# A change to a kernel

A Trainium2 kernel in Tile for eight cores. Each change is traced through the code before it is run; then its result is given, and at the end why.

## The inputs

From the reference program:

~~~python
D_MODEL = 1024
BATCH = 1
SEQ = 1024
DEPTH = 2
CHUNK = 64
Q_BLOCK = 128
RMS_EPS = 1e-6
ROPE_BASE = 10000.0
RET_HEADS = 8
RET_QK_DIM = D_MODEL // RET_HEADS
RET_V_DIM = 2 * RET_QK_DIM
RET_QK_WIDTH = RET_HEADS * RET_QK_DIM
RET_WIDTH = RET_HEADS * RET_V_DIM
RET_IN = 2 * RET_QK_WIDTH + 2 * RET_WIDTH
MLA_HEADS = 8
MLA_NOPE = 128
MLA_ROPE = 64
MLA_V = 128
MLA_WIDTH = MLA_HEADS * MLA_V
Q_LORA = 384
KV_LORA = 256
MLA_IN = Q_LORA + MLA_WIDTH
kernel_name = 'yoco_retention_mla_sandwich'
_drawn_inputs = setup_float32
def setup_float32(seed: int = 0) -> dict:
    key = jax.random.key(0)
    ks = jax.random.split(key, 20)
    n_a = DEPTH // 2
    n_b = DEPTH - n_a
    f32 = jnp.float32
    def w(k, shape, fan_in):
        return jax.random.normal(k, shape, f32) * (fan_in ** -0.5)
    def gain(k, shape):
        return 1.0 + 0.02 * jax.random.normal(k, shape, f32)
    return {
        'x': jax.random.normal(ks[0], (BATCH, SEQ, D_MODEL), f32),
        'g_pre_a': gain(ks[1], (n_a, D_MODEL)),
        'w_in_a': w(ks[2], (n_a, D_MODEL, RET_IN), D_MODEL),
        'gn_gain_a': gain(ks[3], (n_a, RET_WIDTH)),
        'w_out_a': w(ks[4], (n_a, RET_WIDTH, D_MODEL), RET_WIDTH),
        'g_post_a': gain(ks[5], (n_a, D_MODEL)),
        'g_kv': gain(ks[6], (D_MODEL,)),
        'w_kv_a': w(ks[7], (D_MODEL, KV_LORA + MLA_ROPE), D_MODEL),
        'g_kv_lat': gain(ks[8], (KV_LORA,)),
        'w_uk': w(ks[9], (KV_LORA, MLA_HEADS * MLA_NOPE), KV_LORA),
        'w_uv': w(ks[10], (KV_LORA, MLA_WIDTH), KV_LORA),
        'g_pre_b': gain(ks[11], (n_b, D_MODEL)),
        'w_in_b': w(ks[12], (n_b, D_MODEL, MLA_IN), D_MODEL),
        'g_q_lat': gain(ks[13], (n_b, Q_LORA)),
        'w_uq': w(ks[14], (n_b, Q_LORA, MLA_HEADS * (MLA_NOPE + MLA_ROPE)), Q_LORA),
        'w_out_b': w(ks[15], (n_b, MLA_WIDTH, D_MODEL), MLA_WIDTH),
        'g_post_b': gain(ks[16], (n_b, D_MODEL)),
    }
def setup_float32(seed=0):
    import zlib
    import numpy as np
    out = dict(_drawn_inputs(seed))
    spreads = {}
    factors = {'gn_gain_a': 3.107,
     'g_post_a': 2.823,
     'g_kv': 3.754,
     'g_kv_lat': 3.33,
     'g_pre_b': 3.41,
     'g_q_lat': 5.023,
     'g_post_b': 4.973}
    for name, (base, spread) in spreads.items():
        noise = np.random.default_rng([zlib.crc32(name.encode()), seed]).standard_normal(out[name].shape)
        drawn = base * np.exp(spread * noise) if base else spread * noise
        out[name] = __import__('jax').numpy.asarray(drawn.astype(out[name].dtype))
    for name, factor in factors.items():
        out[name] = (out[name] * factor).astype(out[name].dtype)
    return out
def setup_inputs():
    return {k: jnp.asarray(v).astype(jnp.bfloat16) for k, v in setup_float32(0).items()}
~~~

## The kernel

This version passes the check below. Parts that the changes do not touch are left out, as marked.

~~~python
import numpy as np
import ml_dtypes
import concourse.bass as bass
from concourse import mybir
from concourse.kernels.custom_comms.mesh import (
    tile_mesh_alltoall_device,
)
from concourse.libnrt import (
    PhysicalAddress,
    get_dma_mask_from_physical,
    logical_to_physical_core_id,
)
F32 = mybir.dt.float32
BF = mybir.dt.bfloat16
F16 = mybir.dt.float16
ALU = mybir.AluOpType
ACT = mybir.ActivationFunctionType
AX = mybir.AxisListType
GROUPS = [list(range(8))]
EPS = 1e-6
def input_shard_spec():
    return {}
def _tables():
    S, P = 1024, 128
# ... lines 25 to 51 left out
    def phys(lg, node):
        return logical_to_physical_core_id(lg, node, trn_type="TRN2")
# ... lines 54 to 72 left out
def kernel(tc, ins, outs):
# ... lines 74 to 76 left out
    NPC = percore.shape[2]
# ... lines 78 to 90 left out
    xo = wp.tile([128, 1024], BF, name="xo")
    xs = [wp.tile([128, 1024], BF, name=f"x{j}", tag=f"x{j}") for j in range(2)]
    xg = wp.tile([96, 1024], BF, name="xg", tag="x2")
    cstt = wp.tile([128, 256], BF, name="cstt")
    ident, mask = cstt[:, 0:128], cstt[:, 128:256]
    idh = wp.tile([128, 128], F16, name="idh")
    pc = wp.tile([128, NPC], F32, name="pc")
    psc = wp.tile([128, 8], F32, name="psc")
    rtt = wp.tile([128, 8, 2, 64], F16, name="rtt")
    gpa = wp.tile([128, 8], BF, name="gpa")
    wraw = [wp.tile([128, 4, 768], BF, name=f"wraw{k}", tag=f"wr{k}") for k in range(2)]
    def load_win(a, n):
        rows = wia[a * 128:(a + n) * 128, :].rearrange("(k p) c -> p k c", p=128)
        if n == 1:
            for lo, nb, b0, c in ((256, 3, 1, 256), (0, 6, 0, 128)):
                nc.sync.dma_start(
                    out=wraw[a // 4][:, a % 4, lo:lo + 2 * c].rearrange("p (b c) -> p b c", b=2),
                    in_=rows.rearrange("p k (b c) -> p (k b) c", b=nb)[:, b0:b0 + 2, bass.ds(pid * c, c)])
        else:
            for lo, src, c in ((256, 2048, 256), (512, 4096, 256), (0, 0, 128), (128, 1024, 128)):
                nc.sync.dma_start(out=wraw[a // 4][:, a % 4:a % 4 + n, lo:lo + c], in_=rows[:, :, src:src + 8 * c][:, :, bass.ds(pid * c, c)])
    def load_x(j, eng=nc.sync):
        eng.dma_start(out=xs[j][:], in_=x2[j * 128:(j + 1) * 128, :])
    nc.scalar.dma_start(out=cstt[:], in_=d_cst[:, :])
    load_x(0, nc.scalar)
    g8 = wp.tile([8, 128], BF, name="g8")
# ... lines 117 to 124 left out
    nc.sync.dma_start(out=pc[:], in_=d_pc[bass.ds(pid, 1)].squeeze(0))
    nc.sync.dma_start(out=xo[:], in_=x2[bass.ds(pid * 128, 128), :])
    gng = wp.tile([128, 2], BF, name="gng")
    gkv = wp.tile([128, 8], BF, name="gkv")
    gpb = wp.tile([128, 8], BF, name="gpb")
    gql = wp.tile([128, 3], BF, name="gql")
    gkl = wp.tile([128, 2], BF, name="gkl")
    gpoa = wp.tile([128, 1024], BF, name="gpoa")
    gpob = wp.tile([128, 1024], BF, name="gpob")
# ... lines 134 to 136 left out
    def dq(**kw):
        todo.append(kw)
# ... lines 139 to 141 left out
    wka = wp.tile([128, 8, 320], BF, name="wka")
    dq(out=wka[:], in_=ins["w_kv_a"].rearrange("(k p) c -> p k c", p=128))
    wib3 = ins["w_in_b"][0].rearrange("(k p) c -> p k c", p=128)
    wibq = wp.tile([128, 8, 384], BF, name="wibq")
    dq(out=wibq[:], in_=wib3[:, :, 0:384])
    wuq = wp.tile([128, 3, 8, 192], BF, name="wuq")
    dq(out=wuq[:], in_=ins["w_uq"][0].rearrange("(k p) (h c) -> p k h c", p=128, h=8))
    woa = [xp.tile([128, 4, 1024], BF, name=f"woa{k}") for k in range(4)]
# ... lines 150 to 155 left out
    wibg = wp.tile([128, 8, 1024], BF, name="wibg")
    wuk, wuv, wob = [], [], []
    def late_loads():
        for nm, lst, base in (("w_uk", wuk, 0), ("w_uv", wuv, 1)):
            t = wp.tile([128, 2, 1024], BF, name=nm, tag=f"wr{base}")
            nc.sync.dma_start(out=t[:], in_=ins[nm].rearrange("(a p) c -> p a c", p=128))
            lst.extend([t[:, 0, :], t[:, 1, :]])
    def later_loads(after):
        for a in range(2):
            hold(nc.sync.dma_start(out=wibg[:, 4 * a:4 * a + 4, :], in_=wib3[:, 4 * a:4 * a + 4, 384:1408]), after)
        for h in range(8):
            t = wp.tile([128, 1024], BF, name=f"wob{h}", tag=f"x{h}")
            d = nc.sync.dma_start(out=t[:], in_=ins["w_out_b"][0][h * 128:(h + 1) * 128, :])
            hold(d, after)
            wob.append(t)
        d = nc.sync.dma_start(out=gpob[:], in_=ins["g_post_b"][0:1, :].to_broadcast([128, 1024]))
        hold(d, after)
    def hold(d, after):
        tc.add_manual_dep(d.ins, after.ins.name, mybir.DependencyInfo(mybir.DependencyClass.Sync, mybir.DependencyReason.DATA), reason="load after exchange")
    neghalf = wp.tile([128, 8], F32, name="neghalf")
    nc.gpsimd.memset(neghalf[:], -0.5)
    s4s = {}
    for tag in "az":
        s4s[tag] = wp.tile([128, 3, 5], F32, name="s4" + tag)
        nc.gpsimd.memset(s4s[tag][:, 0, 4:5], EPS)
    def rsqrt(o, i):
        return nc.gpsimd.tensor_tensor(out=o, in0=i, in1=neghalf[:, 0:1], op=ALU.pow)
    def rsqrt_of(o, i, c, tag, op=ALU.add, after=None):
        m = sp.tile([128, 1], F32, name="m" + tag)
        if op == ALU.add and not isinstance(c, float):
            i = nc.gpsimd.tensor_tensor(out=m[:], in0=i, in1=c, op=op)
        else:
            i = nc.gpsimd.tensor_scalar(out=m[:], in0=i, scalar1=c, scalar2=None, op0=op)
        if after is not None:
            hold(i, after)
        return rsqrt(o, m[:])
    gnf = wp.tile([128, 2], F32, name="gnf")
    r8 = wp.tile([128, 8], F32, name="r8")
    sq8 = wp.tile([128, 8], F32, name="sq8")
    sk8 = wp.tile([128, 8], F32, name="sk8")
    rh8 = wp.tile([128, 8], F32, name="rh8")
    ss8 = wp.tile([128, 8], F32, name="ss8")
    ms8 = wp.tile([128, 8], F32, name="ms8")
    ms4 = wp.tile([128, 8], F32, name="ms4")
    def stats(j0, j1):
        c = slice(j0, j1)
        for j in range(j0, j1):
            junk = ap_.tile([128, 1024], BF, name="junk", bufs=1)
            nc.scalar.activation(out=junk[:], in_=xs[j][:], func=ACT.Square, accum_out=ss8[:, j:j + 1])
        nc.vector.tensor_scalar(out=ms8[:, c], in0=ss8[:, c], scalar1=1.0 / 1024, scalar2=EPS, op0=ALU.mult, op1=ALU.add)
        xg_i["pow"] = nc.gpsimd.tensor_tensor(out=r8[:, c], in0=ms8[:, c], in1=neghalf[:, c], op=ALU.pow)
        nc.vector.tensor_scalar(out=sq8[:, c], in0=r8[:, c], scalar1=psc[:, 0:1], scalar2=None, op0=ALU.mult)
        nc.vector.tensor_scalar(out=sk8[:, c], in0=r8[:, c], scalar1=psc[:, 1:2], scalar2=None, op0=ALU.mult)
        nc.vector.tensor_scalar(out=ms4[:, c], in0=ms8[:, c], scalar1=4.0, scalar2=None, op0=ALU.mult)
        nc.vector.tensor_scalar(out=rh8[:, c], in0=r8[:, c], scalar1=0.5, scalar2=None, op0=ALU.mult)
    xTs = wp.tile([128, 3, 16, 2, 8], F16, name="xTs", tag="x3")
    yin = wp.tile([128, 8, 256], F16, name="yin")
    xTg = [xp.tile([128, 8, 256], F16, name=f"xTg{m}") for m in range(2)] + [yin]
    xg_i = {}
    def exchange_x():
        jg = ap_.tile([96, 1024], BF, name="junk", bufs=1)
        sg = sp.tile([96, 1], F32, name="sg")
        nc.scalar.activation(out=jg[:], in_=xg[:], func=ACT.Square, scale=1.0 / 32, accum_out=sg[:])
        mg = sp.tile([96, 1], F32, name="mg")
        xg_i["mean"] = nc.vector.tensor_scalar(out=mg[:], in0=sg[:], scalar1=EPS, scalar2=None, op0=ALU.add)
        rg = sp.tile([96, 1], F32, name="rg")
        i = nc.gpsimd.tensor_tensor(out=rg[:], in0=mg[:], in1=neghalf[0:96, 0:1], op=ALU.pow)
        dg = ap_.tile([96, 96], F16, name="dgx", bufs=1)
        xg_i["diag"] = nc.vector.tensor_scalar(out=dg[:], in0=ident[0:96, 0:96], scalar1=rg[:], scalar2=None, op0=ALU.mult)
# ... lines 225 to 229 left out
    def transpose_xg(after):
        dg = xg_i["scale"]
        for hf in range(2):
            p = bank([128, 4, 6, 16], F32, "xgp", "DF"[hf])
            for k in range(4):
                kk = 4 * hf + k
                mm = nc.tensor.matmul(p[:, k].rearrange("p j i -> p (j i)"), lhsT=xg[:, kk * 128:(kk + 1) * 128], rhs=dg[:], start=True, stop=True)
                hold(mm, after)
            for m in range(3):
                xg_i[hf, m] = nc.scalar.copy(out=xTs[:, m, :, :, 4 * hf:4 * hf + 4], in_=p[:, :, 2 * m:2 * m + 2, :].rearrange("p k j i -> p i j k"))
        return mm
    def send_x():
        flat = [t[:] for t in xTg]
        with tc.collective(replica_groups=GROUPS, shared_outs=flat, sems=3) as cc:
            incs = []
            for m in range(3):
                incs.append(cc.remote_dma_broadcast_einops(flat[m], xTs[:, m].rearrange("p i j k -> p (i j k)"), remote_sem=cc.sems[m], repeat="R p f -> S p R f"))
            for m in range(3):
                cc.wait_inc(cc.sems[m], incs[m], acquire=[flat[m]])
    def rest_loads(after):
        with nc.allow_non_contiguous_dma(reason="gains by partition"):
            for kw in todo:
                hold(nc.sync.dma_start(**kw), after)
    win = [xp.tile([128, 768], F16, name=f"win{k}") for k in range(8)]
    ysend = wp.tile([128, 8, 256], F16, name="ysend")
    ps_cm = tc.psum_pool(name="ps", bufs=1)
    pp = ps_cm.__enter__()
    BUFS = {"A": 2, "B": 1, "C": 2, "D": 1, "E": 1, "F": 1}
    def bank(shape, dt, name, tag):
        return pp.tile(shape, dt, name=name, tag=tag, bufs=BUFS[tag])
    if True:
        LAG = 4
        xT, pqk, pvg, ev, Rs = {}, {}, {}, {}, {}
        def transposes(j):
            p = bank([128, 8, 128], BF, "xTp", "C")
            for k in range(8):
                mm = nc.tensor.transpose(p[:, k, :], xs[j][:, k * 128:(k + 1) * 128], ident)
            xT[j] = xp.tile([128, 8, 128], BF, name=f"xT{j % 4}", tag=f"xT{j % 4}")
            (nc.scalar.copy if j else nc.vector.tensor_copy)(out=xT[j][:], in_=p[:])
            return mm
        def alloc(j):
            pqk[j] = bank([128, 256], F32, "pqk", "E" if j == 1 else "B")
            pvg[j] = bank([128, 512], F32, "pvg", "A")
        pe_last, pe_hold = [], []
        def pe2(mm):
            for a in pe_hold:
                hold(mm, a)
            return mm
        def pe(mm):
            if pe_last:
                hold(mm, pe_last.pop())
            return mm
        def xk(j, k):
            return xT[j][:, k, :] if j < 2 else xTg[j // 2 - 1][:].rearrange("p r (i j k) -> p (r i) j k", j=2, k=8)[:, :, j % 2, k]
        def project(j, k, part):
            if part >= 2:
                c = slice(256 * (part - 2), 256 * (part - 1))
                return pe(nc.tensor.matmul(pvg[j][:, c], lhsT=xk(j, k), rhs=win[k][:, 256 * (part - 1):256 * part], start=(k == 0), stop=(k == 7)))
            if part == 0:
                return pe(nc.tensor.matmul(pqk[j][:], lhsT=xk(j, k), rhs=win[k][:, 0:256], start=(k == 0), stop=(k == 7)))
            return pe(nc.tensor.matmul(pvg[j][:], lhsT=xk(j, k), rhs=win[k][:, 256:768], start=(k == 0), stop=(k == 7)))
        qrs, key = {}, {}
        def evac(j):
            if j < 2:
                evac_vg(j)
                evac_qk(j)
            else:
                evac_qk(j)
                evac_vg(j)
        def evac_qk(j):
            qk = ap_.tile([128, 2, 2, 64], F16, name="qk")
            if j < 2:
                for a, sc8 in enumerate((sq8, sk8)):
                    nc.vector.tensor_scalar(out=qk[:, a].rearrange("p a b -> p (a b)"), in0=pqk[j][:, a * 128:(a + 1) * 128], scalar1=sc8[:, j:j + 1], scalar2=None, op0=ALU.mult)
                return evac_rope(j, qk)
            nc.scalar.activation(out=qk[:, 0].rearrange("p a b -> p (a b)"), in_=pqk[j][:, 0:128], func=ACT.Copy, scale=sq8[:, j:j + 1])
            nc.scalar.activation(out=qk[:, 1].rearrange("p a b -> p (a b)"), in_=pqk[j][:, 128:256], func=ACT.Copy, scale=sk8[:, j:j + 1])
            evac_rope(j, qk)
        def evac_vg(j):
            v = ap_.tile([128, 256], F16, name="v", bufs=4)
            nc.scalar.activation(out=v[:], in_=pvg[j][:, 0:256], func=ACT.Copy, scale=r8[:, j:j + 1])
            th = ap_.tile([128, 256], F16, name="th")
            nc.scalar.activation(out=th[:], in_=pvg[j][:, 256:512], func=ACT.Tanh, scale=rh8[:, j:j + 1])
            u = ap_.tile([128, 256], F32, name="u", bufs=4)
            nc.vector.scalar_tensor_tensor(out=u[:], in0=th[:], scalar=1.0, in1=pvg[j][:, 256:512], op0=ALU.add, op1=ALU.mult)
            ev[j] = (v, u)
        def evac_rope(j, qk):
            t1 = ap_.tile([128, 2, 2, 64], F16, name="t1")
            t2 = ap_.tile([128, 2, 2, 64], F16, name="t2")
            qr = ap_.tile([128, 2, 2, 64], F16, name="qr", bufs=4)
            cosb = rtt[:, j, 0:1, :].to_broadcast([128, 4, 64])
            sinb = rtt[:, j, 1:2, :].to_broadcast([128, 4, 64])
            f4 = "p a b c -> p (a b) c"
            nc.vector.tensor_tensor(out=t1[:].rearrange(f4), in0=qk[:].rearrange(f4), in1=cosb, op=ALU.mult)
            nc.vector.tensor_tensor(out=t2[:].rearrange(f4), in0=qk[:].rearrange(f4), in1=sinb, op=ALU.mult)
            nc.vector.tensor_tensor(out=qr[:, :, 0], in0=t1[:, :, 0], in1=t2[:, :, 1], op=ALU.subtract)
            key["qr", j] = nc.vector.tensor_tensor(out=qr[:, :, 1], in0=t1[:, :, 1], in1=t2[:, :, 0], op=ALU.add)
            qrs[j] = qr
        ph = {}
        def phase1(j):
            qr = qrs[j]
            qkTp = bank([128, 2, 128], F16, "qkTp", "C")
            for a in range(2):
                mm = nc.tensor.transpose(qkTp[:, a, :], qr[:, a].rearrange("p a b -> p (a b)"), idh[:])
                if a == 0:
                    pe(mm)
            qkT = ap_.tile([128, 2, 128], F16, name="qkT")
            key["qkT", j] = (nc.scalar.copy if j >= 5 else nc.vector.tensor_copy)(out=qkT[:], in_=qkTp[:])
            ph[j] = qkT
            return mm
        def phase1b(j):
# ... lines 341 to 344 left out
            if j < 7:
                R = bank([128, 256], F32, "R", "F")
# ... lines 347 to 349 left out
                Rs[j + 1] = ap_.tile([128, 256], F16, name="Rsb")
                nc.scalar.activation(out=Rs[j + 1][:], in_=R[:], func=ACT.Copy, scale=psc[:, 2:3])
            PT = ap_.tile([128, 128], F16, name="PT")
# ... lines 353 to 355 left out
        def phase2(j):
            v, u = ev[j]
            qkT, PT = ph[j]
            O = bank([128, 256], F32, "O", "A" if j == 6 else "E")
# ... lines 360 to 362 left out
            st = sp.tile([128, 6], F32, name="st")
            key["bn", j] = nc.vector.bn_stats(out=st[:], in_=O[:])
            mv = sp.tile([128, 2], F32, name="mv")
            nc.vector.bn_aggr(out=mv[:], in_=st[:])
            if j < 7:
                ve = sp.tile([128, 2], F32, name="ve")
                rs = sp.tile([128, 2], F32, name="rs")
                key["vr"] = ve, rs
            ve, rs = key["vr"]
            col = slice(j // 7, j // 7 + 1)
            key["ve", j] = nc.vector.tensor_scalar(out=ve[:, col], in0=mv[:, 1:2], scalar1=EPS, scalar2=ms4[:, j:j + 1], op0=ALU.add, op1=ALU.mult)
            if j == 7:
                nc.gpsimd.tensor_tensor(out=rs[:], in0=ve[:], in1=neghalf[:, 0:2], op=ALU.pow)
            elif j < 6:
                pw = rsqrt(rs[:, 0:1], ve[:, 0:1])
            rs = rs[:, col]
            def fold(eng, i):
                w_, g_ = ((wka, gkv), (wibq, gpb))[i // 8]
                k = i % 8
                return eng.tensor_scalar(out=w_[:].bitcast(F16)[:, k, :], in0=w_[:, k, :], scalar1=g_[:, k:k + 1], scalar2=None, op0=ALU.mult)
            if 1 <= j < 5:
                for i in range(3):
                    hold(fold(nc.gpsimd, 4 * (j - 1) + i) if j < 4 or i < 2 else fold(nc.vector, 14), pw)
                hold(fold(nc.vector, 4 * (j - 1) + 3), pw)
            z1 = ap_.tile([128, 256], F32, name="z1")
# ... lines 388 to 390 left out
        def phase3(j):
            z1, rs = ph[j]
            z = ap_.tile([128, 256], F16, name="z")
# ... lines 394 to 407 left out
        aq = xp.tile([128, 384], F32, name="aq")
        ak = xp.tile([128, 320], F32, name="ak")
        sx = sp.tile([128, 1], F32, name="sx")
        xoT = wp.tile([128, 8, 128], BF, name="xoT", tag="x4")
        def x_transposes(after):
            p = bank([128, 8, 128], BF, "xoTp", "C")
            for k in range(8):
                mm = nc.tensor.transpose(p[:, k, :], xo[:, k * 128:(k + 1) * 128], ident)
                hold(mm, after)
            hold(nc.scalar.copy(out=xoT[:], in_=p[:]), after)
            junk = ap_.tile([128, 1024], BF, name="junk", bufs=1)
            hold(nc.scalar.activation(out=junk[:], in_=xo[:], func=ACT.Square, accum_out=sx[:]), after)
        zs = {}
        xmm = [(n, wl, acc, k) for n, wl, acc in ((320, wla, ak), (384, wlb, aq)) for k in range(8)]
        xps = {}
        def x_part(count, after):
            for i in range(count):
                n, wl, acc, k = xmm.pop(0)
                if k == 0:
                    xps[n] = bank([128, n], F32, "pa", "F" if n == 320 else "D")
                mm = nc.tensor.matmul(xps[n][:], lhsT=xoT[:, k, :], rhs=wl[:, k, :], start=(k == 0), stop=(k == 7))
                if i == 0:
                    hold(mm, after)
                xps["last"] = mm
                if k == 7:
                    hold(nc.scalar.copy(out=acc[:], in_=xps[n][:]), zs[7])
        wqr = wp.tile([128, 3, 8, 128], BF, name="wqr")
        warm = wp.tile([128, 512], BF, name="warm")
        nc.vector.memset(warm[:], 0.0)
        pwarm = bank([128, 512], F32, "pwarm", "F")
        def warmers(n, after=None, w=512):
            pwarm = bank([128, 512], F32, "pwarm", "F")
            for i in range(n):
                mm = nc.tensor.matmul(pwarm[:, 0:w], lhsT=warm[:, 0:128], rhs=warm[:, 0:w], start=True, stop=True)
                if i == 0 and after is not None:
                    hold(mm, after)
# ... lines 444 to 453 left out
        alloc(0)
        alloc(1)
        for k in range(8 + LAG):
            if k < 8:
                i = nc.vector.tensor_scalar(out=win[k][:], in0=wraw[k // 4][:, k % 4, :], scalar1=gpa[:, k:k + 1], scalar2=None, op0=ALU.mult)
                if k > 0:
                    hold(i, xg_i["diag"])
                if k == 3:
                    for hf in range(2):
                        hold(xg_i[hf, 0], i)
            for j, kk in ((0, k), (1, k if k < 4 else k - LAG)):
                if kk < 8 and (j == 0 or k < 4 or kk >= 4):
                    project(j, kk, 1)
                    mm = project(j, kk, 0)
            if k < 3:
                warmers(2, mm, 256)
            if k == 5:
                for hf in range(2):
                    for m in (1, 2):
                        hold(xg_i[hf, m], mm)
            if k == 7:
                evac(0)
        send_x()
        def late(j):
            if j == 3:
                late_loads()
                for a in range(3):
                    hold(nc.vector.tensor_copy(out=wqr[:, a, :, 0:64], in_=wuq[:, a, :, 128:192]), O_mm)
                    hold(nc.vector.tensor_copy(out=wqr[:, a, :, 64:96], in_=wuq[:, a, :, 160:192]), O_mm)
                    hold(nc.vector.tensor_copy(out=wqr[:, a, :, 96:128], in_=wuq[:, a, :, 128:160]), O_mm)
            if j == 2:
                x_transposes(O_mm)
        def proj(j, part):
            for k in range(8):
                mm = project(j, k, part)
            return mm
        alloc(2)
        for j in range(2):
            evac(j + 1)
            pe_last.append(mm)
            pe_last.append(proj(j + 2, 1))
            if j == 0:
                rest_loads(pe_last[0])
            pe_last.append(phase1(j))
            mm = proj(j + 2, 0)
            pe_hold.append(mm)
            phase1b(j)
            O_mm = phase2(j)
            pe_hold.pop()
            if j == 0:
                hold(nc.vector.tensor_copy(out=gnf[:], in_=gng[:]), O_mm)
            if j > 0:
                phase3(j - 1)
            alloc(j + 3)
        for j in range(2, 5):
            phase1(j)
            evac(j + 1)
            if j > 2:
                alloc(j + 2)
            proj(j + 2, 1)
            phase1b(j)
            proj(j + 2, 0)
            O_mm = phase2(j)
            phase3(j - 1)
            late(j)
        phase1(5)
        evac(6)
        alloc(7)
        proj(7, 0)
        phase1b(5)
        proj(7, 2)
        evac_qk(7)
        phase2(5)
        phase1(6)
        phase3(4)
        proj(7, 3)
        phase1(7)
        phase1b(6)
        phase2(6)
        evac_vg(7)
        phase1b(7)
        phase3(5)
        last = phase2(7)
        phase3(6)
        mm7 = phase3(7)
        hold(key["bn", 6], key["PT", 7])
        hold(key["z1", 6], key["ve", 7])
        x_part(5, last)
        x_part(11, mm7)
        warmers(11, xps["last"], 256)
    tile_mesh_alltoall_device(tc, yin[:], ysend[:], replica_groups=GROUPS)
    gf = wp.tile([128, 5], F32, name="gf")
    hold(nc.vector.tensor_copy(out=gf[:, 0:3], in_=gql[:]), zs[7])
    hold(nc.vector.tensor_copy(out=gf[:, 3:5], in_=gkl[:]), zs[7])
    ones = wp.tile([128, 128], F16, name="ones")
    nc.gpsimd.memset(ones[:], 1.0)
    tT = xp.tile([128, 8, 128], F16, name="tT", tag="xT0")
    h1 = wp.tile([128, 1024], F16, name="h1")
    def quarters(mm, gain, tag, each=None, total=None):
        s4 = s4s[tag]
        t = []
        for qd in range(4):
            c = slice(qd * 256, (qd + 1) * 256)
            py = bank([128, 256], F32, "py", "AABD"[qd])
            mm(py, c)
            tt = ap_.tile([128, 256], F16, name="tt" + tag, bufs=4)
            jk = ap_.tile([128, 512], BF, name="jk")
            def squares():
                nc.scalar.activation(out=jk[:, 0:256], in_=py[:], func=ACT.Square, scale=1.0 / 32, accum_out=s4[:, 0, qd:qd + 1])
            if each is None:
                squares()
            if each is None and qd == 3:
                total(s4)
            nc.vector.tensor_tensor(out=tt[:], in0=py[:], in1=gain[:, c], op=ALU.mult)
            if each is not None:
                squares()
            t.append(tt)
            if each is not None:
                each(qd, c, tt, s4)
        return t, s4
    def y_scale(s4, tag):
        s1 = sp.tile([128, 1], F32, name="s1" + tag)
        i = nc.vector.reduce_sum(out=s1[:], in_=s4[:, 0, :], axis=AX.X)
        if tag == "a":
            hold(last_jv[0], i)
        r2 = sp.tile([128, 1], F32, name="r" + tag)
        rsqrt(r2[:], s1[:])
        return r2
    def residual(t, r2, res, dst, after=None, qds=range(4)):
        for qd in qds:
            c = slice(qd * 256, (qd + 1) * 256)
            i = nc.vector.scalar_tensor_tensor(out=dst[:, c], in0=t[qd][:], scalar=r2[:], in1=res[:, c], op0=ALU.mult, op1=ALU.add)
            if after is not None:
                hold(i, after)
    wgh = wibg[:].bitcast(F16)
    def mm_a(py, c):
        for kt in range(16):
            mm = nc.tensor.matmul(py[:], lhsT=yin[:, kt // 2, (kt % 2) * 128:(kt % 2 + 1) * 128],
                                  rhs=woa[kt // 4][:, kt % 4, c], start=(kt == 0), stop=(kt == 15))
            if not wob:
                later_loads(mm)
    plq = bank([128, 384], F32, "plq", "E")
    plk = bank([128, 320], F32, "plk", "F")
    last_lat, last_jv = [], []
    def lat_part(qd, c, tt, s4):
        p = bank([128, 2, 128], F16, "tTp", "C")
        for a in range(2):
            nc.tensor.transpose(p[:, a, :], tt[:, a * 128:(a + 1) * 128], idh[:])
        k2 = slice(2 * qd, 2 * qd + 2)
        tT_i = nc.vector.tensor_copy(out=tT[:, k2, :], in_=p[:])
        for pl, wl in ((plq, wlb), (plk, wla)):
            for k in (2 * qd, 2 * qd + 1):
                last_lat.append(nc.tensor.matmul(pl[:], lhsT=tT[:, k, :], rhs=wl[:, k, :], start=(k == 0), stop=(k == 7)))
        jk = ap_.tile([128, 512], BF, name="jk")
        nc.scalar.activation(out=jk[:, 0:256], in_=tt[:], func=ACT.Square, scale=(EPS / 1024) ** 0.5, accum_out=s4[:, 1, qd:qd + 1])
        jv = ap_.tile([128, 256], BF, name="jv")
        last_jv[:] = [nc.vector.scalar_tensor_tensor(out=jv[:], in0=tt[:], scalar=2 * EPS / 1024, in1=xo[:, c], op0=ALU.mult, op1=ALU.mult, accum_out=s4[:, 2, qd:qd + 1])]
        for k, at, eng in GATE_FOLD:
            if at == qd:
                o, i, g = wgh[:, k, :], wibg[:, k, :], gpf[:, k:k + 1]
                if eng == "A":
                    nc.scalar.activation(out=o, in_=i, func=ACT.Copy, scale=g)
                else:
                    i = (nc.gpsimd if eng == "P" else nc.vector).tensor_scalar(out=o, in0=i, scalar1=g, scalar2=None, op0=ALU.mult)
                    if eng == "V":
                        hold(i, tT_i)
    GATE_FOLD = ((0, 0, "P"), (1, 0, "P"), (2, 1, "A"), (3, 1, "A"), (4, 2, "V"), (5, 2, "V"), (6, 2, "A"), (7, 2, "V"))
    gpf = wp.tile([128, 8], F32, name="gpf")
    nc.vector.tensor_copy(out=gpf[:], in_=gpb[:])
    t, s4 = quarters(mm_a, gpoa, "a", lat_part)
    r2 = y_scale(s4, "a")
    s1 = sp.tile([128, 2], F32, name="s12")
    s12_i = nc.vector.reduce_sum(out=s1[:], in_=s4[:, 1:3, 0:4], axis=AX.X)
    sxe = sp.tile([128, 1], F32, name="sxe")
    nc.vector.tensor_scalar(out=sxe[:], in0=sx[:], scalar1=EPS / 1024, scalar2=EPS * EPS, op0=ALU.mult, op1=ALU.add)
    lk = ap_.tile([128, 320], F16, name="lk", bufs=1)
    lq = ap_.tile([128, 384], F16, name="lq", bufs=1)
    lq_i = nc.vector.scalar_tensor_tensor(out=lq[:], in0=plq[:], scalar=r2[:], in1=aq[:], op0=ALU.mult, op1=ALU.add)
    hold(lq_i, s12_i)
    lk_i = nc.vector.scalar_tensor_tensor(out=lk[:], in0=plk[:], scalar=r2[:], in1=ak[:], op0=ALU.mult, op1=ALU.add)
    e1 = sp.tile([128, 1], F32, name="e1")
    nc.gpsimd.tensor_scalar(out=e1[:], in0=s1[:, 0:1], scalar1=r2[:], scalar2=s1[:, 1:2], op0=ALU.mult, op1=ALU.add)
    em = sp.tile([128, 1], F32, name="em")
    nc.gpsimd.tensor_scalar(out=em[:], in0=e1[:], scalar1=r2[:], scalar2=sxe[:], op0=ALU.mult, op1=ALU.add)
    def keep_warm(n, after):
        p = bank([128, 256], F32, "pwarm", "B")
        for i in range(n):
            mm = nc.tensor.matmul(p[:], lhsT=warm[:, 0:128], rhs=warm[:, 0:256], start=True, stop=True)
            if i == 0:
                hold(mm, after)
    lat = wp.tile([128, 6, 128], F16, name="lat")
    def norm_scale(src, n, tag):
        jk = ap_.tile([128, 512], BF, name="jk")
        s2 = sp.tile([128, 1], F32, name="s" + tag)
        nc.scalar.activation(out=jk[:, 0:n], in_=src, func=ACT.Square, scale=n ** -0.5, accum_out=s2[:])
        r = sp.tile([128, 1], F32, name="r" + tag)
        return r, rsqrt_of(r[:], s2[:], em[:], "v" + tag)
    last_dg = []
    def diag(r, tag, after=None):
        dg = ap_.tile([128, 128], F16, name="dg" + tag, bufs=1)
        i = nc.vector.tensor_scalar(out=dg[:], in0=idh[:], scalar1=r[:], scalar2=None, op0=ALU.mult)
        if after is not None:
            hold(i, after)
        last_dg[:] = [i]
        return dg
    def transposed(src, n, a0, g0, tag, dg=None, after=None):
        p = bank([128, n // 128, 128], F16 if dg is None else F32, "p" + tag, "C")
        for a in range(n // 128):
            if dg is None:
                mm = nc.tensor.transpose(p[:, a, :], src[:, a * 128:(a + 1) * 128], idh[:])
            else:
                mm = nc.tensor.matmul(p[:, a, :], lhsT=src[:, a * 128:(a + 1) * 128], rhs=dg[:], start=True, stop=True)
                hold(mm, after)
        if dg is None:
            i = nc.vector.tensor_tensor(out=lat[:, a0:a0 + n // 128, :], in0=p[:], in1=gf[:, g0:g0 + n // 128].unsqueeze(2).to_broadcast([128, n // 128, 128]), op=ALU.mult)
        else:
            for a in range(n // 128):
                i = nc.scalar.activation(out=lat[:, a0 + a, :], in_=p[:, a, :], func=ACT.Copy, scale=gf[:, g0 + a:g0 + a + 1])
        return mm, i
    keep_warm(3, last_lat[-1])
    keep_warm(4, last_lat[-1])
    rq, pwq = norm_scale(lq[:], 384, "q")
    mm, ev_k = transposed(lk[:, 0:256], 256, 0, 3, "k")
    rk, pwk = norm_scale(lk[:, 0:256], 256, "k")
    kr = ap_.tile([128, 64], F16, name="kr")
    a1 = ap_.tile([128, 64], F32, name="a1")
    a2 = ap_.tile([128, 64], F32, name="a2")
    hold(nc.vector.tensor_tensor(out=a1[:], in0=lk[:, 256:320], in1=pc[:, 128:192], op=ALU.mult), ev_k)
    hold(nc.vector.tensor_tensor(out=a2[:], in0=lk[:, 256:320], in1=pc[:, 192:256], op=ALU.mult), ev_k)
    nc.vector.tensor_tensor(out=kr[:, 0:32], in0=a1[:, 0:32], in1=a2[:, 32:64], op=ALU.subtract)
    nc.vector.tensor_tensor(out=kr[:, 32:64], in0=a1[:, 32:64], in1=a2[:, 0:32], op=ALU.add)
    r1 = sp.tile([128, 1], F32, name="r1")
    rsqrt_of(r1[:], em[:], 1.0 / EPS, "1", ALU.mult, pwk)
    xp_cm.__exit__(None, None, None)
    lp_cm = tc.sbuf_pool(name="lp", bufs=1, reuse_waits="tile")
    lp = lp_cm.__enter__()
    u2 = lp.tile([128, 8, 128], F16, name="u2")
    ks = lp.tile([128, 2, 8, 128], F16, name="ks")
    ki = lp.tile([128, 2, 8, 128], F16, name="ki")
    qst = lp.tile([128, 2, 8, 128], F16, name="qs")
    qit = lp.tile([128, 2, 8, 128], F16, name="qi")
    qs2, qi = [qst[:, a] for a in range(2)], [qit[:, a] for a in range(2)]
    vs = lp.tile([128, 8, 128], F16, name="vs")
    vi = lp.tile([128, 8, 128], F16, name="vi")
    os_ = lp.tile([128, 8, 128], F16, name="os_")
    oi = lp.tile([128, 8, 128], F16, name="oi")
    every = [t[:].rearrange("p r a n -> p (r a n)").bitcast(BF)[:, 0:1792].rearrange("p (r c) -> p r c", r=7) for t in (ks, qst, ki, qit)]
    dgq = diag(rq, "q", ev_k)
    dgk = diag(rk, "k", last_dg[0])
    pk = []
    for hf in range(2):
        pk.append(bank([128, 4, 128], F32, "pk", "A"))
        for h in range(4):
            for a in range(2):
                m = nc.tensor.matmul(pk[hf][:, h, :], lhsT=wuk[a][:, (hf * 4 + h) * 128:(hf * 4 + h + 1) * 128], rhs=lat[:, a, :], start=(a == 0), stop=(a == 1))
                if hf == 1:
                    hold(m, mm)
        mm = m
        if hf == 0:
            keep_warm(1, mm)
            mm, ev_lat = transposed(lq[:], 384, 3, 0, "q", dgq, mm)
    rbp = bank([128, 128], F32, "rb", "C")
    rb_mm = nc.tensor.matmul(rbp[:], lhsT=ones[:], rhs=dgk[:], start=True, stop=True)
    rbk = ap_.tile([128, 128], F32, name="rbk", bufs=1)
    rb_done = nc.vector.tensor_copy(out=rbk[:], in_=rbp[:])
    hold(rb_mm, mm)
    def v_part(hf, tag, after):
        pv = bank([128, 4, 128], F32, "pv", tag)
        for a in range(2):
            v_mm = nc.tensor.matmul(pv[:], lhsT=lat[:, a, :], rhs=wuv[a][:, hf * 512:(hf + 1) * 512], start=(a == 0), stop=(a == 1))
            hold(v_mm, after)
        vh = vs[:, hf * 4:hf * 4 + 4, :]
        if hf:
            return v_mm, nc.vector.tensor_scalar(out=vh, in0=pv[:], scalar1=rk[:], scalar2=None, op0=ALU.mult)
        return v_mm, nc.scalar.activation(out=vh, in_=pv[:], func=ACT.Copy, scale=rk[:])
    def k_evac(hf):
        h4 = slice(hf * 4, hf * 4 + 4)
        return nc.vector.tensor_tensor(out=ks[:, 0, h4, :], in0=pk[hf][:], in1=rbk[:].unsqueeze(1).to_broadcast([128, 4, 128]), op=ALU.mult)
    dr1 = diag(r1, "1", rb_done)
    for hf in range(2):
        k_ev = k_evac(hf)
    kr_copy = []
    def rotary():
        krp = bank([128, 128], F32, "krp", "C")
        for a in range(2):
            hold(nc.tensor.matmul(krp[a * 64:(a + 1) * 64, :], lhsT=kr[:], rhs=dr1[:], start=True, stop=True), qm)
        kr_copy.append(nc.scalar.copy(out=lat[:, 2, :], in_=krp[:]))
        i = nc.vector.tensor_copy(out=ks[:, 1], in_=lat[:, 2:3, :].to_broadcast([128, 8, 128]))
        hold(i, k_ev)
        return i
    for slot, tags, wt in ((1, "EB", wqr), (0, "FD", wuq)):
        for hf in range(2):
            h4 = slice(hf * 4, hf * 4 + 4)
            pq = bank([128, 4, 128], F32, "pq", tags[hf])
            for h in range(4):
                for a in range(3):
                    qm = nc.tensor.matmul(pq[:, h, :], lhsT=wt[:, a, hf * 4 + h, 0:128], rhs=lat[:, 3 + a, :], start=(a == 0), stop=(a == 2))
            if slot and hf == 0:
                kv_done = rotary()
            if slot:
                rope_i = nc.vector.tensor_tensor(out=qs2[1][:, h4], in0=pq[:], in1=pc[:, 256:384].unsqueeze(1).to_broadcast([128, 4, 128]), op=ALU.mult)
                hold(rope_i, kv_done)
            else:
                ev_q = nc.scalar.copy(out=qs2[0][:, h4], in_=pq[:])
    dr12 = ap_.tile([128, 128], F16, name="dr12", bufs=1)
    hold(nc.scalar.mul(dr12[:], dr1[:], r2[:]), kr_copy[0])
    hn = wp.tile([128, 8, 128], F16, name="hn")
    for hf in range(2):
        k4 = slice(hf * 4, hf * 4 + 4)
        hnp = bank([128, 4, 128], F32, "hnp", "C")
        for k in range(4):
            kk = hf * 4 + k
            hold(nc.tensor.matmul(hnp[:, k, :], lhsT=xo[:, kk * 128:(kk + 1) * 128], rhs=dr1[:], start=True, stop=False), qm)
            hn_mm = nc.tensor.matmul(hnp[:, k, :], lhsT=t[kk // 2][:, (kk % 2) * 128:(kk % 2 + 1) * 128], rhs=dr12[:], start=False, stop=True)
        hn_i = (nc.vector.tensor_copy if hf else nc.scalar.copy)(out=hn[:, k4], in_=hnp[:])
    residual(t, r2, xo, h1, hn_i, (0, 1))
    ra = (t, r2, xo, h1)
    v_mm, i = v_part(0, "A", hn_mm)
    v_mm, i = v_part(1, "A", hn_mm)
    pairs = [(ki[:, 0], ks[:, 0]), (ki[:, 1], ks[:, 1]), (qi[1], qs2[1]), (qi[0], qs2[0]), (vi[:], vs[:])]
    with tc.collective(replica_groups=GROUPS, shared_outs=[d for d, _ in pairs], sems=5) as cc:
        incs = [cc.remote_dma_broadcast_einops(d, a, remote_sem=sem, rearrange="R P S F -> S P R F") for (d, a), sem in zip(pairs, cc.sems)]
        for (d, _), sem, inc in zip(pairs, cc.sems, incs):
            cc.wait_inc(sem, inc, acquire=[d])
    def gate(h, tag, after):
        pg = bank([128, 128], F32, "pg", tag)
        for k in range(8):
            mm = nc.tensor.matmul(pg[:], lhsT=wgh[:, k, h * 128:(h + 1) * 128], rhs=hn[:, k, :], start=(k == 0), stop=(k == 7))
            if k == 0:
                hold(mm, after)
        th2 = ap_.tile([128, 128], F16, name="th2")
        nc.scalar.activation(out=th2[:], in_=pg[:], func=ACT.Tanh, scale=0.5)
        return nc.vector.scalar_tensor_tensor(out=u2[:, h], in0=th2[:], scalar=1.0, in1=pg[:], op0=ALU.add, op1=ALU.mult)
    SC = 192.0 ** -0.5
    negone = wp.tile([128, 1], F32, name="negone")
    nc.vector.memset(negone[:], -1.0)
    nb = no = 0
    sct, ptt = {}, {}
    def scores(j):
        nonlocal nb
        if j == 0:
            return scores01()
        blocks = []
        m2 = sp.tile([128, 2], F32, name="mx2")
        for b in range(0, j + 1, 4):
            e = min(b + 4, j + 1)
            sc = bank([128, 4, 128], F32, "sc", "ABAD"[nb % 4])
            nb += 1
            last = e == j + 1
            nc.tensor.matmul(sc[:, 0:e - b, :], lhsT=qi[0][:, j, :], rhs=ki[:, 0, b:e, :], start=True, stop=False)
            nc.tensor.matmul(sc[:, 0:e - b, :], lhsT=qi[1][:, j, :], rhs=ki[:, 1, b:e, :], start=False, stop=not last)
            if last:
                mm = nc.tensor.matmul(sc[:, j - b, :], lhsT=ident, rhs=mask, start=False, stop=True)
            nc.vector.reduce_max(out=m2[:, b // 4:b // 4 + 1], in_=sc[:, 0:e - b, :], axis=AX.XY)
            blocks.append((b, e, sc))
        nm = sp.tile([128, 1], F32, name="nm")
        if len(blocks) == 2:
            nc.vector.tensor_scalar(out=nm[:], in0=m2[:, 0:1], scalar1=m2[:, 1:2], scalar2=-SC, op0=ALU.max, op1=ALU.mult)
        else:
            nc.vector.tensor_scalar(out=nm[:], in0=m2[:, 0:1], scalar1=-SC, scalar2=None, op0=ALU.mult)
        sct[j] = (blocks, nm)
        return mm
    def scores01():
        nonlocal nb
        sc = bank([128, 4, 128], F32, "sc", "ABAD"[nb % 4])
        nb += 1
        m2 = sp.tile([128, 2], F32, name="mx2")
        for j, b in ((0, 0), (1, 1)):
            nc.tensor.matmul(sc[:, b:b + j + 1, :], lhsT=qi[0][:, j, :], rhs=ki[:, 0, 0:j + 1, :], start=True, stop=False)
            nc.tensor.matmul(sc[:, b:b + j + 1, :], lhsT=qi[1][:, j, :], rhs=ki[:, 1, 0:j + 1, :], start=False, stop=False)
            mm = nc.tensor.matmul(sc[:, b + j, :], lhsT=ident, rhs=mask, start=False, stop=True)
        for j, b in ((0, 0), (1, 1)):
            nc.vector.reduce_max(out=m2[:, j:j + 1], in_=sc[:, b:b + j + 1, :], axis=AX.XY)
        nm = sp.tile([128, 2], F32, name="nm2")
        nc.vector.tensor_scalar(out=nm[:], in0=m2[:], scalar1=-SC, scalar2=None, op0=ALU.mult)
        sct[0] = (sc, nm)
        return mm
    def softmax01():
        sc, nm = sct[0]
        sm = sp.tile([128, 2], F32, name="sm")
        Pt = ap_.tile([128, 8, 128], F16, name="Pt", bufs=3)
        ri = sp.tile([128, 2], F32, name="ri2")
        for j, b in ((0, 0), (1, 1)):
            nc.scalar.activation(out=Pt[:, b:b + j + 1, :], in_=sc[:, b:b + j + 1, :], func=ACT.Exp, scale=SC, bias=nm[:, j:j + 1], accum_out=sm[:, j:j + 1])
        nc.vector.reciprocal(out=ri[:], in_=sm[:])
        for j, b in ((0, 0), (1, 1)):
            nc.vector.tensor_scalar(out=Pt[:, b:b + j + 1, :], in0=Pt[:, b:b + j + 1, :], scalar1=ri[:, j:j + 1], scalar2=0.5, op0=ALU.mult, op1=ALU.mult)
        ptt[0] = ([(0, 3, sc)], Pt, None)
    def softmax(j):
        if j == 0:
            return softmax01()
        blocks, nm = sct[j]
        sm = sp.tile([128, 2], F32, name="sm")
        Pt = ap_.tile([128, 8, 128], F16, name="Pt", bufs=3)
        for b, e, sc in blocks:
            nc.scalar.activation(out=Pt[:, b:e, :], in_=sc[:, 0:e - b, :], func=ACT.Exp, scale=SC, bias=nm[:], accum_out=sm[:, b // 4:b // 4 + 1])
        ri = sp.tile([128, 1], F32, name="ri")
        if len(blocks) == 2:
            s1 = sp.tile([128, 1], F32, name="s1")
            nc.gpsimd.tensor_tensor(out=s1[:], in0=sm[:, 0:1], in1=sm[:, 1:2], op=ALU.add)
            nc.gpsimd.tensor_tensor(out=ri[:], in0=s1[:], in1=negone[:], op=ALU.pow)
        else:
            nc.vector.reciprocal(out=ri[:], in_=sm[:, 0:1])
        if j < 3:
            nc.vector.tensor_scalar(out=Pt[:, 0:j + 1, :], in0=Pt[:, 0:j + 1, :], scalar1=ri[:], scalar2=0.5, op0=ALU.mult, op1=ALU.mult)
            ptt[j] = (blocks, Pt, None)
            return
        dp = ap_.tile([128, 128], F16, name="dp")
        nc.gpsimd.tensor_scalar(out=dp[:], in0=idh[:], scalar1=ri[:], scalar2=0.5, op0=ALU.mult, op1=ALU.mult)
        ptt[j] = (blocks, Pt, dp)
    def transp(j, tag="C"):
        blocks, Pt, dp = ptt[j]
        PTs = ap_.tile([128, 8, 128], F16, name="PTs")
        if j == 4:
            ptp = bank([128, 5, 128], F16, "ptp", tag)
            for i in range(5):
                mm = nc.tensor.transpose(ptp[:, i, :], Pt[:, i, :], idh[:])
            nc.vector.tensor_copy(out=PTs[:, 0:5], in_=ptp[:])
            ptt[j] = (PTs, dp)
            return mm
        for b, e, _ in blocks:
            ptp = bank([128, 4, 128], F16, "ptp", tag)
            for i in range(b, e):
                mm = nc.tensor.transpose(ptp[:, i - b, :], Pt[:, i, :], idh[:])
            (nc.scalar.copy if b and j < 7 else nc.vector.tensor_copy)(out=PTs[:, b:e], in_=ptp[:, 0:e - b])
        ptt[j] = (PTs, dp)
        return mm
    os4 = []
    def values(j):
        nonlocal no
        PTs, dp = ptt[j]
        oT = bank([128, 2, 128], F32, "oT", "FE"[no % 2])
        no += 1
        if j == 0:
            for d, b, e in ((0, 0, 1), (1, 1, 3)):
                for i in range(b, e):
                    mm = nc.tensor.matmul(oT[:, d, :], lhsT=vi[:, i - b, :], rhs=PTs[:, i, :], start=(i == b), stop=(i == e - 1))
            nc.scalar.copy(out=os_[:, 0:2, :], in_=oT[:])
            return mm
        if j == 4:
            oR = bank([128, 128], F32, "oR", "A")
            hold(nc.tensor.matmul(oR[:], lhsT=ones[:], rhs=dp[:], start=True, stop=True), last_t)
            ob = ap_.tile([128, 2, 128], F32, name="ob")
            nc.scalar.copy(out=ob[:, 1, :], in_=oR[:])
        elif j >= 3:
            nc.tensor.matmul(oT[:, 1, :], lhsT=ones[:], rhs=dp[:], start=True, stop=True)
        for i in range(j + 1):
            mm = nc.tensor.matmul(oT[:, 0, :], lhsT=vi[:, i, :], rhs=PTs[:, i, :], start=(i == 0), stop=(i == j))
        if j == 4:
            os4.append(nc.vector.tensor_tensor(out=os_[:, j, :], in0=oT[:, 0, :], in1=ob[:, 1, :], op=ALU.mult))
        elif j >= 3:
            ob = ap_.tile([128, 2, 128], F32, name="ob")
            nc.scalar.copy(out=ob[:], in_=oT[:])
            nc.gpsimd.tensor_tensor(out=os_[:, j, :], in0=ob[:, 0, :], in1=ob[:, 1, :], op=ALU.mult)
        else:
            nc.scalar.copy(out=os_[:, j, :], in_=oT[:, 0, :])
        return mm
    gate(0, "E", v_mm)
    order = [0, 3, 7, 6, 5, 4, 2]
    NT = len(order)
    scores(order[0])
    last_s = scores(order[1])
    softmax(order[0])
    for n in range(NT - 1):
        if n + 2 < NT:
            last_s = scores(order[n + 2])
        if n < 2:
            gate(1 + n, "FE"[n], last_s)
        if n + 2 < NT:
            softmax(order[n + 1])
        if n + 3 == NT:
            softmax(order[n + 2])
        last_o = transp(order[n])
        if n + 2 == NT:
            last_t = last_o = transp(order[n + 1], "D")
        if n > 0:
            last_o = values(order[n - 1])
        if n in (3, 4):
            gate(n, "C", last_o)
    for n in (NT - 2, NT - 1):
        last_o = values(order[n])
    for h in (5, 6, 7):
        u_last = gate(h, "BAD"[h - 5], last_o)
    keep_warm(6, last_o)
    residual(*ra, os4[0], (2, 3))
    tile_mesh_alltoall_device(tc, oi[:], os_[:], replica_groups=GROUPS)
    res = wp.tile([128, 1024], BF, name="res")
    yT = ap_.tile([128, 8, 128], F16, name="yT", bufs=1)
    for hf, h4 in enumerate((slice(0, 4), slice(4, 7), slice(7, 8))):
        i = nc.vector.tensor_tensor(out=yT[:, h4], in0=oi[:, h4], in1=u2[:, h4], op=ALU.mult)
        if hf == 0:
            tc.add_manual_dep(u_last.ins, i.ins.name, mybir.DependencyInfo(mybir.DependencyClass.NoSync, mybir.DependencyReason.DATA), reason="issue order")
    def mm_b(py, c):
        for h in range(8):
            nc.tensor.matmul(py[:], lhsT=yT[:, h, :], rhs=wob[h][:, c], start=(h == 0), stop=(h == 7))
    rz = []
    t, s4 = quarters(mm_b, gpob, "z", None, lambda s4: rz.append(y_scale(s4, "z")))
    residual(t, rz[0], h1, res)
    qs = [slice(qd * 256, (qd + 1) * 256) for qd in range(4)]
    parts = [(0, 1, 2), (0, 2, 4), (0, 4, 8), (1, 1, 4), (1, 4, 8), (2, 1, 4), (2, 4, 8), (3, 1, 4), (3, 4, 8)]
    gather0(tc, every, [res[:, c] for c in qs], parts)
    for hf in range(2):
        hc = slice(hf * 512, (hf + 1) * 512)
        nc.scalar.dma_start(out=out[0][0:128, hc], in_=res[:, hc])
    with tc.If(pid == 0):
        for qd, a, b in parts:
            nc.sync.dma_start(out=out[0][a * 128:b * 128, qs[qd]].rearrange("(r p) f -> p r f", p=128), in_=every[qd][:, a - 1:b - 1])
    for cm in (ps_cm, lp_cm, sp_cm, ap_cm, wp_cm):
        cm.__exit__(None, None, None)
~~~

## The check

Each version is built for the chip and then run in the instruction-level simulator with its race detector on. The run must end, and the outputs must be finite and agree with the reference within bounds. A version can fail by a data race, a semaphore race, a deadlock, NaN or inf, wrong values, a read of memory that it has not written, or a refusal by the build. The simulator fills memory that was never written with NaN and refuses most reads of bytes that still belong to an earlier tile. Tile gives a tile its slot at its first write; tiles of one tag take their slots in the order in which the code first writes them, while other ready work may be reordered; a deadlock over slots is found when the kernel is built. The race detector takes semaphore waits and drains, with what follows from them, as order. Queue order serves between TensorE's matmuls and transposes, except in the row-tile case below; on another engine it does not order a compute instruction's write after an earlier compute instruction's read, whatever the distance. It also counts as data races, when nothing orders them, two engines on one PSUM bank and 32-partition quadrant, reads included; two matmuls from different row tiles of one tiling mode into one bank and quadrant; and two Pool instructions in which different Q7 cores both read or both write the same 16 partitions, the cores being counted from each operand's start partition. A wait on an engine's compute instruction covers its earlier compute instructions. Most reads of SBUF or PSUM bytes last written under another tensor's name are refused, padding included.

## Change 1, to the kernel above

~~~diff
--- before.py
+++ after.py
@@ -579,10 +579,10 @@
         r2 = sp.tile([128, 1], F32, name="r" + tag)
         rsqrt(r2[:], s1[:])
         return r2
-    def residual(t, r2, res, dst, after=None, qds=range(4)):
+    def residual(t, r2, res, dst, after=None, qds=range(4), eng=nc.vector):
         for qd in qds:
             c = slice(qd * 256, (qd + 1) * 256)
-            i = nc.vector.scalar_tensor_tensor(out=dst[:, c], in0=t[qd][:], scalar=r2[:], in1=res[:, c], op0=ALU.mult, op1=ALU.add)
+            i = eng.scalar_tensor_tensor(out=dst[:, c], in0=t[qd][:], scalar=r2[:], in1=res[:, c], op0=ALU.mult, op1=ALU.add)
             if after is not None:
                 hold(i, after)
     wgh = wibg[:].bitcast(F16)
@@ -766,10 +766,9 @@
             hold(nc.tensor.matmul(hnp[:, k, :], lhsT=xo[:, kk * 128:(kk + 1) * 128], rhs=dr1[:], start=True, stop=False), qm)
             hn_mm = nc.tensor.matmul(hnp[:, k, :], lhsT=t[kk // 2][:, (kk % 2) * 128:(kk % 2 + 1) * 128], rhs=dr12[:], start=False, stop=True)
         hn_i = (nc.vector.tensor_copy if hf else nc.scalar.copy)(out=hn[:, k4], in_=hnp[:])
-    residual(t, r2, xo, h1, hn_i, (0, 1))
     ra = (t, r2, xo, h1)
     v_mm, i = v_part(0, "A", hn_mm)
-    v_mm, i = v_part(1, "A", hn_mm)
+    v_mm, i = v_part(1, "D", hn_mm)
     pairs = [(ki[:, 0], ks[:, 0]), (ki[:, 1], ks[:, 1]), (qi[1], qs2[1]), (qi[0], qs2[0]), (vi[:], vs[:])]
     with tc.collective(replica_groups=GROUPS, shared_outs=[d for d, _ in pairs], sems=5) as cc:
         incs = [cc.remote_dma_broadcast_einops(d, a, remote_sem=sem, rearrange="R P S F -> S P R F") for (d, a), sem in zip(pairs, cc.sems)]
@@ -913,6 +912,7 @@
     NT = len(order)
     scores(order[0])
     last_s = scores(order[1])
+    residual(*ra, last_s, (0, 1), nc.gpsimd)
     softmax(order[0])
     for n in range(NT - 1):
         if n + 2 < NT:
~~~

### Trace

1. Hunks in order.
   - `residual` gains `eng=nc.vector`, and its instruction becomes `eng.scalar_tensor_tensor`.
   - `residual(t, r2, xo, h1, hn_i, (0, 1))`, a Vector call before the collective, is removed. `v_part(1, ...)` moves from PSUM tag A (2 slots) to D (1 slot).
   - After `last_s = scores(order[1])` comes `residual(*ra, last_s, (0, 1), nc.gpsimd)`: two Pool instructions that read t[0], t[1], r2 and xo[:, 0:512] and write h1[:, 0:512].

2. Names and values. `ra = (t, r2, xo, h1)` is still assigned before use, and `last_s` is the mask matmul that `scores(3)` returns. Between `ra` and the new call, t is not rebound in the printed outer scope; `t, s4 = quarters(mm_b, ...)` comes much later. `c` covers 0:256 and 256:512 for qd 0 and 1. Shapes are [128, 256] throughout, with r2 [128, 1] F32.

3. Are all operands legal on Pool? t[qd] is `ap_.tile([128, 256], F16, name="tta", bufs=4)`, r2 is from `sp`, xo and h1 from `wp`. The PSUM tile `py` was consumed earlier by the gain multiply, so no operand is in PSUM, which the Trainium skill bars to Pool (PSUM page). Dtypes F16, BF, F32 in and F16 out: Pool already mixes BF in and F16 out in `fold`, and pointer scalars in `e1`. The printed kernel has no other `nc.gpsimd.scalar_tensor_tensor`, and the Trainium skill does not say whether Pool takes that form. No printed line refuses it, so a residual doubt stays with the build.

4. Do the moved reads still find their data? The tag "tta" has four slots and exactly four tiles; the second `quarters` makes "ttz". xo is its own tile with no shared tag, and its only printed writer is the early load. r2 has name "ra"; the other sp names here, "rq", "rk", "r1", "ri" among them, differ from it, so nothing takes its slot. t lives in `ap_`, not in `xp`, so `xp_cm.__exit__` leaves it alone.

5. What did the removed call order? Its two Vector instructions waited on `hn_i` through `hold`. No later printed line holds on them. The h1 columns 0:512 are next read by `residual(t, rz[0], h1, res)`; Tile tracks that write-to-read pair across Pool and Vector. Columns 512:1024 come from Vector in `residual(*ra, os4[0], (2, 3))`, on disjoint bytes. Both new Pool instructions start at partition 0, so each Q7 core keeps its own 16 partitions, as with neighbours such as `dp`.

6. Tag D by hand: the pq of slot 0, hf 1, is D and is read by `ev_q = nc.scalar.copy`. Then v1 takes the slot, held on `hn_mm`, and is read by the Vector multiply with rk. The next D is nb=3, the second block of `scores(7)`, which needs that multiply. v1 needs nothing from scores, so no circle. Size: [128, 4, 128] F32 is 2048 bytes, one bank.

7. Tag A by hand: pk0 slot 0, pk1 slot 1, v0 slot 0, then sc of nb=0 in slot 1 after `k_evac(1)`, and nb=2 in slot 0 after v0's ScalarE copy. Later A tiles (nb 4, 6, 8, 10, oR, gate 6, py) alternate with shifted parity. Each waits on the reader of the tile two before it: for oR in `values(4)` that is sc of nb=8, read by the Exp of `softmax(4)`, already coded earlier. That wait points backwards only.

8. Could Pool block itself? The new instructions wait on the scores(3) matmul, which waits on the collective's qi and ki. Any Pool work of the collective precedes them in code and does not depend on h1. Later Pool work, the `dp` of softmax(3) and the sums of softmax(7), is fed by scores and ScalarE; its place behind the residual only delays it. The matmuls of scores(3) need B, last held by pq and freed by `rope_i`, so `last_s` completes.

9. PSUM banks: v0 and v1 now sit under different tags, hence different banks, one read by ScalarE and one by Vector. No engine shares a bank without the tracked dependency. `exchange_x`, `gather0` and the phase bodies are left out in whole or part; none touches the changed bytes in printed lines.

10. Weighing: no race, stale slot or cycle was found. The riskiest new access is the Pool `scalar_tensor_tensor` write of h1, closed for memory by all-SBUF operands and by Tile's tracked read in the last `residual`; engine support for the form is the remaining doubt. The forecast is a pass, with a build refusal as the main alternative.

Verdict before the run: it passes the check (chance of passing: 74 in 100).

### Result

The version was refused by the build.

~~~text
ValueError: I-1349: Engine Pool is invalid for TensorScalarPtr instruction. Must be DVE. A scalar_tensor_tensor runs only on the Vector engine (DVE), and the compiler refuses the program. Use nc.vector.scalar_tensor_tensor
~~~

## Trying a fix

Step 3 left open whether Pool takes the three-operand form; the build says it does not. In I-1349, `TensorScalarPtr` is the instruction made from `eng.scalar_tensor_tensor` in `residual`, and Pool is the engine passed by the added call with `nc.gpsimd`. The calls for columns 512:1024 and for `res` keep the default `nc.vector` and are legal; no other printed `scalar_tensor_tensor` is on Pool. The repair has to compute t * r2 + xo on Pool in forms that engine already runs here: `tensor_scalar` with a pointer scalar, then `tensor_tensor`. Putting the product in the slice of `dst` needs no new tile and leaves t intact. Returning the call to Vector would undo the move to Pool.

~~~diff
--- before.py
+++ after.py
@@ -583,5 +583,11 @@
         for qd in qds:
             c = slice(qd * 256, (qd + 1) * 256)
-            i = eng.scalar_tensor_tensor(out=dst[:, c], in0=t[qd][:], scalar=r2[:], in1=res[:, c], op0=ALU.mult, op1=ALU.add)
+            if eng is nc.gpsimd:
+                i = eng.tensor_scalar(out=dst[:, c], in0=t[qd][:], scalar1=r2[:], scalar2=None, op0=ALU.mult)
+                if after is not None:
+                    hold(i, after)
+                i = eng.tensor_tensor(out=dst[:, c], in0=dst[:, c], in1=res[:, c], op=ALU.add)
+            else:
+                i = eng.scalar_tensor_tensor(out=dst[:, c], in0=t[qd][:], scalar=r2[:], in1=res[:, c], op0=ALU.mult, op1=ALU.add)
             if after is not None:
                 hold(i, after)
~~~

Pool now gets four instructions of two forms it already runs, all in SBUF and from partition 0, so the refused form is gone. Tile tracks the product's read in `h1`, and both halves wait on `last_s`. No space or slot is added. The product is rounded once more to F16, which is small beside the bfloat16 result. What remains is the mixed F16 and BF input of the addition and any fault hidden by the refusal, such as the move of v1 to tag D. Chance of passing: 87 in 100.

The patched version passed the check.

The pass confirms that the split form builds and keeps the values within bounds in the simulator, mixed F16 and BF inputs of the addition included; the patched version was not run on a chip. The patch cures the fault for the check and keeps both the later place on Pool and tag D. It gives up the single instruction per quarter and rounds the product to F16 in `h1`. No other printed place needs mending.

## Why change 1 failed

The rule that decides the case comes from the message: a scalar_tensor_tensor belongs to the Vector engine alone, wherever its operands lie. Before the change `residual` named `nc.vector` itself, so no caller could send the instruction elsewhere. The new parameter `eng` removed that protection, and the build refused the kind of instruction; the message names no fault of order, slots or PSUM tags.

On a chip. The build refuses this version, so no program exists and nothing reaches a chip.

The trace in hindsight. Step 3 went wrong. It noted that the printed kernel has "no other `nc.gpsimd.scalar_tensor_tensor`" and then closed with "No printed line refuses it", which lets the absence of a rule stand in for support. Its parallel with `fold` and `e1` does not carry over: those are `tensor_scalar` calls, with one tensor stream and scalars, a different instruction. Step 10 then ranked the doubt below a pass.

The printed code gave a strong hint. Every printed `scalar_tensor_tensor` in the kernel before the change, in `evac_vg`, `lat_part`, `lq_i`, `lk_i`, `gate` and `residual`, is on `nc.vector`. The compute calls printed for Pool are `tensor_tensor`, `tensor_scalar` and `memset`, and in `values` its product is a `tensor_tensor`. The code gives suspicion rather than proof.

The patched version passed with the later place on Pool and with `v_part(1, "D", hn_mm)`, which agrees with the conclusions of steps 6, 7 and 8 that tags D and A and the Pool order close no circle.

To carry over. When a change moves an instruction to another engine, check that exact instruction kind on that engine: here scalar_tensor_tensor is refused on Pool although tensor_scalar and tensor_tensor run there.
